# A change to a kernel

A Trainium2 kernel in Tile. Each change is traced through the code before it is run; then its result is given, and at the end why.

## The inputs

From the reference program:

~~~python
D_MODEL = 1024
BATCH = 1
SEQ = 256
DEPTH = 2
N_MIXERS = 2
N_EVEN = (DEPTH + 1) // 2
N_ODD = DEPTH // 2
ALPHA = (2.0 * DEPTH) ** 0.25
BETA_INIT = (8.0 * DEPTH) ** -0.25
LN_EPS = 1e-5
GDN_K_HEADS = 4
GDN_V_HEADS = 8
GDN_HEAD_K = 128
GDN_HEAD_V = 128
GDN_KDIM = GDN_K_HEADS * GDN_HEAD_K
GDN_VDIM = GDN_V_HEADS * GDN_HEAD_V
GDN_CONV = 4
GDN_CHUNK = 64
GDN_QKV = 2 * GDN_KDIM + GDN_VDIM
GDN_IN = GDN_QKV + GDN_VDIM + 2 * GDN_V_HEADS
GDN_EPS = 1e-6
SWA_Q_HEADS = 16
SWA_KV_HEADS = 2
SWA_GROUP = SWA_Q_HEADS // SWA_KV_HEADS
SWA_HEAD_DIM = 64
SWA_WINDOW = 128
SWA_BLOCK = 128
SWA_QDIM = SWA_Q_HEADS * SWA_HEAD_DIM
SWA_KVDIM = SWA_KV_HEADS * SWA_HEAD_DIM
SWA_IN = SWA_QDIM + 2 * SWA_KVDIM
REL_BUCKETS = 32
REL_MAX_DIST = 128
FFN_DIM = 2816
N_EXPERTS = 8
TOP_K = 2
EXPERT_DIM = 3584
kernel_name = 'hybrid_gdn_swa_moe_deepnorm'
~~~

The reference program's inputs, by name, type and shape:

~~~text
x: float32 [1, 256, 1024]
a_w_in: float32 [1, 1024, 3088]
a_conv_w: float32 [1, 4, 2048]
a_a_log: float32 [1, 8]
a_dt_bias: float32 [1, 8]
a_norm_w: float32 [1, 128]
a_w_out: float32 [1, 1024, 1024]
b_w_in: float32 [1, 1024, 1280]
b_b_in: float32 [1, 1280]
b_sinks: float32 [1, 16]
b_w_out: float32 [1, 1024, 1024]
rel_bias: float32 [32, 16]
ffn_w_gate: float32 [1, 1024, 2816]
ffn_w_up: float32 [1, 1024, 2816]
ffn_w_down: float32 [1, 2816, 1024]
moe_router: float32 [1, 1024, 8]
moe_w_gate: float32 [1, 8, 1024, 3584]
moe_w_up: float32 [1, 8, 1024, 3584]
moe_w_down: float32 [1, 8, 3584, 1024]
ln_g: float32 [2, 2, 1024]
ln_b: float32 [2, 2, 1024]
~~~

## The kernel

This version passes the check below. Parts that the changes do not touch are left out, as marked.

~~~python
import math
from contextlib import ExitStack
from itertools import chain, cycle
import concourse.bass as bass
import concourse.tile as tile
from concourse import mybir
from concourse._compat import with_exitstack
import concourse._compat as _compat
def _warn_once_fixed(msg, *args, **kwargs):
    pass
_compat.warn_once_per_call_stack = _warn_once_fixed
try:
# ... lines 13 to 22 left out
P = 128
D = 1024
T = 256
KC = D // P
# ... lines 27 to 30 left out
E = 8
NE = 8
# ... lines 33 to 39 left out
C_EX, C_SP, C_W = 896, 904, 906
SPARE = E * P
ROWS = SPARE + T
HALF = P // 2
PAD = 30
def constants():
    import numpy as np
    c = np.zeros((P, C_W + D), np.float32)
    i = np.arange(P)
    c[:, C_ID:C_ID + P] = np.eye(P)
    c[:, C_TRIU:C_TRIU + P] = i[:, None] <= i[None, :]
    c[:, C_TRIS:C_TRIS + P] = i[:, None] < i[None, :]
    c[:, C_IOTA:C_IOTA + P] = i[None, :]
    c[:, C_J:C_J + P] = np.eye(P)[:, ::-1]
    for n, b in enumerate((16, 32)):
        top = i[(i // b) % 2 == 0]
        c[:, C_MB + 64 * n:C_MB + 64 * (n + 1)] = i[:, None] // b == top[None, :] // b + 1
    c[:, C_EX:C_EX + E] = P * np.arange(E)[None, :]
    c[:, C_SP:C_SP + 2] = SPARE + i[:, None] + P * np.arange(2)[None, :]
    df = np.maximum(i, 1).astype(np.float32)
    large = 16 + (np.log(df / np.float32(16)) / np.float32(math.log(8.0)) * np.float32(16)).astype(np.int32)
    bucket = np.where(i < 16, i, np.minimum(large, 31))
    c[:32, C_OH:C_OH + P] = bucket[None, :] == np.arange(32)[:, None]
    return c
@with_exitstack
def kernel_body(ctx: ExitStack, tc: tile.TileContext, A, out):
    nc = tc.nc
    V, S, G, PE = nc.vector, nc.scalar, nc.gpsimd, nc.tensor
    small = ctx.enter_context(tc.tile_pool(name="small", bufs=2))
    small.tile([P, PAD], F32, name="pad", bufs=1)
    per = ctx.enter_context(tc.tile_pool(name="per", bufs=1))
    ps_pool = ctx.enter_context(tc.tile_pool(name="ps", bufs=1, space=bass.MemoryType.PSUM))
    ps_bufs = {"mm": 2, "tr": 2, "acc": 4}
    dram = ctx.enter_context(tc.tile_pool(name="dram", bufs=1, space=bass.MemoryType.DRAM))
    ring_a = ctx.enter_context(tc.tile_pool(name="ring_a", bufs=3))
    split = ctx.enter_context(tc.tile_pool(name="split", bufs=4))
    ident = per.tile([P, P], F32, name="ident")
    cst = per.tile([P, C_EX - P], F32, name="cst")
    def cs(c, n=P):
        return cst[:, c - P:c - P + n]
    triu, tris, iota, flip = cs(C_TRIU), cs(C_TRIS), cs(C_IOTA), cs(C_J)
    def bank(tag):
        return ps_pool.tile([P, 512], F32, name=tag, tag=tag, bufs=ps_bufs[tag])
    def mm(n=512):
        return bank("mm")[:, :n]
    def trb():
        return bank("tr")
    def accb():
        return bank("acc")
    def raw_in(pool, tag, **kw):
        return lambda: pool.tile([P, 2048], F32, name="raw", tag=tag, **kw)
    base = [raw_in(ring_a, "raw")] * 3
    raws = [cycle(base)]
    def more_ring(c, name, bufs, keep=()):
        pool = c.enter_context(tc.tile_pool(name=name, bufs=bufs))
        turns = base + [raw_in(pool, "raw")] * bufs + list(keep)
        def go():
            while True:
                turns.append(turns.pop(0))
                yield turns[-1]
        raws[0] = go()
        return turns
    quanta = [4]
    behind = [None]
    turn = [None]
    subs = []
    def unit(src, a, b, pieces=1):
        raw = next(raws[0])()
        n = a * b
        for c in range(pieces):
            w = slice(c * b // pieces, (c + 1) * b // pieces)
            nc.sync.dma_start(raw[:, :n].rearrange("p (a b) -> p a b", a=a)[:, :, w], src[:, :, w])
        hi = split.tile([P, 2048], F32R, name="hi", tag="hi")
        lo = split.tile([P, 2048], F32R, name="lo", tag="lo")
        nq = quanta[0]
        with ExitStack() as late:
            if behind[0] is not None:
                late.enter_context(tc.issue_after(behind[0].ins))
            for q in range(nq):
                c = slice(q * n // nq, (q + 1) * n // nq)
# ... lines 120 to 125 stand in the diff
            return [unit(v[:, 0:4, c0:c0 + n], 4, n), unit(v[:, 4:8, c0:c0 + n], 4, n)]
        return [unit(v[:, :, c0:c0 + n], 8, n)]
    def up(n=512):
        return accb()[:, :n]
    def mm3(ps, xh, xl, whs, first, last):
        n = len(whs)
        for k, (wh, _) in enumerate(whs):
            PE.matmul(ps, xh(k), wh, start=first and k == 0, stop=False)
            PE.matmul(ps, xl(k), wh, start=False, stop=False)
        for k, (_, wl) in enumerate(whs):
            PE.matmul(ps, xh(k), wl, start=False, stop=last and k == n - 1)
    def mm3_steps(ps, xh, xl, whs, first, last):
        n = len(whs)
        for k, (wh, _) in enumerate(whs):
            PE.matmul(ps, xh(k), wh, start=first and k == 0, stop=False)
            PE.matmul(ps, xl(k), wh, start=False, stop=False)
            yield
        for k, (_, wl) in enumerate(whs):
            turn[0] = PE.matmul(ps, xh(k), wl, start=False, stop=last and k == n - 1)
            if k % 2:
                yield
    def lin_steps(xT, us, ps, n, tb):
        per_u = KC // len(us)
        for u, (wh, wl) in enumerate(us):
            yield from mm3_steps(ps, lambda k: xT[0][:, u * per_u + k, tb * P:(tb + 1) * P],
                                 lambda k: xT[1][:, u * per_u + k, tb * P:(tb + 1) * P],
                                 [(wh[:, k, :], wl[:, k, :]) for k in range(per_u)],
                                 u == 0, u == len(us) - 1)
    def rows_steps(xT, us, ps, tb, u0, nu):
        for u, (wh, wl) in enumerate(us):
            for h in range(2):
                yield from mm3_steps(ps[h], lambda k: xT[0][:, 2 * (u0 + u) + k, tb * P:(tb + 1) * P],
                                     lambda k: xT[1][:, 2 * (u0 + u) + k, tb * P:(tb + 1) * P],
                                     [(wh[:, k, h * 512:(h + 1) * 512], wl[:, k, h * 512:(h + 1) * 512]) for k in range(2)],
                                     u0 + u == 0, u0 + u == nu - 1)
    def take(steps, n):
        for _ in range(n):
            if next(steps, 0) == 0:
                return
    def lin(xT, blocks, us, ps, order):
        for bi, tb in order:
            w, c0, n, bk = blocks[bi]
            if bi not in us:
                us[bi] = colunits(w, c0, n)
            if (bi, tb) not in ps:
                ps[bi, tb] = bk(n)
            per_u = KC // len(us[bi])
            for u, (wh, wl) in enumerate(us[bi]):
                mm3(ps[bi, tb], lambda k: xT[0][:, u * per_u + k, tb * P:(tb + 1) * P],
                    lambda k: xT[1][:, u * per_u + k, tb * P:(tb + 1) * P],
                    [(wh[:, k, :], wl[:, k, :]) for k in range(per_u)],
                    u == 0, u == len(us[bi]) - 1)
    def linear(xT, w, c0, n, bank=mm):
        us = colunits(w, c0, n)
        ps = [bank(n) for _ in range(2)]
        per_u = KC // len(us)
        for u, (wh, wl) in enumerate(us):
            for tb in range(2):
                mm3(ps[tb], lambda k: xT[0][:, u * per_u + k, tb * P:(tb + 1) * P],
                    lambda k: xT[1][:, u * per_u + k, tb * P:(tb + 1) * P],
                    [(wh[:, k, :], wl[:, k, :]) for k in range(per_u)],
                    u == 0, u == len(us) - 1)
        return ps
    def linear_rows(xT, w, nfc, done, tail, ahead=()):
        v = w.rearrange("(f p) n -> p f n", p=P)
        nu = nfc // 2
        ps = [[accb(), accb()] for _ in range(2)]
        def part(u, wts, tb):
            wh, wl = wts
            for h in range(2):
                mm3(ps[tb][h], lambda k: xT[0][:, 2 * u + k, tb * P:(tb + 1) * P],
                    lambda k: xT[1][:, 2 * u + k, tb * P:(tb + 1) * P],
                    [(wh[:, k, h * 512:(h + 1) * 512], wl[:, k, h * 512:(h + 1) * 512]) for k in range(2)],
                    u == 0, u == nu - 1)
        for u in range(nu - tail):
            wts = unit(v[:, 2 * u:2 * u + 2, :], 2, D)
            for tb in range(2):
                part(u, wts, tb)
        last = [unit(v[:, 2 * u:2 * u + 2, :], 2, D) for u in range(nu - tail, nu)]
        for tb in range(2):
            for n, wts in enumerate(last):
# ... lines 207 to 209 left out
            behind[0] = done(tb, ps[tb])
        ahead[1]()
    def split4(src, dst, tb, g):
# ... lines 213 to 216 left out
        hi = dst[0][:, 4 * g:4 * g + 4, tb * P:(tb + 1) * P]
        S.copy(hi, pv)
        V.tensor_sub(dst[1][:, 4 * g:4 * g + 4, tb * P:(tb + 1) * P], pv, hi.bitcast(F32))
# ... lines 220 to 222 left out
    def new_xT(name, t):
        return tuple(per.tile([P, KC, T], F32R, name=name + n, tag=t + n) for n in "hl")
# ... lines 225 to 227 left out
        V.tensor_scalar(t.bitcast(I32), a.bitcast(I32), 1, None, op0=OP.logical_shift_right)
# ... lines 229 to 238 left out
    def ln_params(n, queue=None):
        i, j = divmod(n, 2)
        gb = per.tile([P, 2, D], F32, name="lngb", tag="lngb")
        g, b = gb[:, 0], gb[:, 1]
        for t, w in ((g, "ln_g"), (b, "ln_b")):
            (queue or nc.sync).dma_start(t, A[w][i, j:j + 1, :].to_broadcast([P, D]))
        return g, b
    def layer_norm(xt, g, b):
# ... lines 247 to 255 left out
        for c in range(2):
            s = slice(c * 512, (c + 1) * 512)
            V.scalar_tensor_tensor(xt[:, s], xt[:, s], mv[:, 0:1], g[:, s], op0=OP.subtract, op1=OP.mult)
            last = V.scalar_tensor_tensor(xt[:, s], xt[:, s], rs, b[:, s], op0=OP.mult, op1=OP.add)
        return last
    def norm(lnp, name):
        def done(tb, ps):
            for h in range(2):
                s = slice(h * 512, (h + 1) * 512)
                V.scalar_tensor_tensor(x[tb][:, s], x[tb][:, s], ALPHA, ps[h], op0=OP.mult, op1=OP.add)
            last = layer_norm(x[tb], *lnp)
            return last
        return done
    def norm_and_split(lnp, dst, name):
        def done(tb, ps):
            last = norm(lnp, name)(tb, ps)
            splitT(x[tb], dst, tb)
            return last
        return done
    nc.scalar.dma_start(ident, A["consts"][:, 0:P])
    for tb in range(2):
        for h in range(2):
            nc.sync.dma_start(x[tb][:, h * 512:(h + 1) * 512], A["x"][0, tb * P:(tb + 1) * P, h * 512:(h + 1) * 512])
    gctx = ctx.enter_context(ExitStack())
    xT = new_xT("x0T", "A")
    for tb in range(2):
        splitT(x[tb], xT, tb)
    gp = gctx.enter_context(tc.tile_pool(name="gdn", bufs=1))
    tokp = gctx.enter_context(tc.tile_pool(name="tok", bufs=3))
    w_in = A["a_w_in"][0]
    def project(c0):
        ps = linear(xT, w_in, c0, 512)
        tk = tokp.tile([P, 2, 512], F32, name="tk", tag="tk", bufs=1)
        for tb in range(2):
            S.copy(tk[:, tb, :], ps[tb])
        return tk
    bar = tokp.tile([P, KC, 16], F32, name="bar", tag="db", bufs=2)
# ... lines 293 to 306 left out
    for tb in range(2):
# ... lines 308 to 310 left out
    bah = tokp.tile([P, KC, 16], F32R, name="bah", tag="es", bufs=2)
    bal = tokp.tile([P, KC, 16], F32R, name="bal", tag="es", bufs=2)
    S.copy(bah, bar)
    V.tensor_sub(bal, bar, bah.bitcast(F32))
    pba = accb()
    for n, (w_, x_) in enumerate(((bah, 0), (bah, 1), (bal, 0))):
        for k in range(KC):
            PE.matmul(pba[:16, :T], w_[:, k, :], xT[x_][:, k, :], start=n == 0 and k == 0, stop=n == 2 and k == KC - 1)
# ... lines 319 to 321 left out
    for tb in range(2):
# ... lines 323 to 345 left out
    S.activation(beta, beta, AF.Exp, scale=-1.0)
# ... lines 347 to 360 left out
    for tb in range(2):
# ... lines 362 to 369 left out
    for tb in range(2):
# ... lines 371 to 384 left out
    V.tensor_scalar(beta, beta, 1.0, None, op0=OP.add)
    V.reciprocal(beta, beta)
    def conv(tk, c0, dst):
        for pr in range(2):
# ... lines 389 to 393 left out
            for c in range(2):
                ch = c0 + 2 * pr + c
# ... lines 396 to 421 left out
    for tb in range(2):
        for q4 in range(2):
# ... lines 424 to 426 left out
            S.copy(EdT[:, tb, 4 * q4:4 * q4 + 4, :].rearrange("p h t -> p (h t)"), p)
# ... lines 428 to 439 left out
    for tb in range(2):
# ... lines 441 to 444 left out
    for tb in range(2):
        nc.sync.dma_start(A16[64 * tb:64 * tb + 64], blocks(dA, tb))
    for tb in range(2):
        for q4 in range(2):
# ... lines 449 to 451 left out
            S.copy(Up[:, tb, 4 * q4:4 * q4 + 4, :].rearrange("p h t -> p (h t)"), p)
# ... lines 453 to 458 left out
    for tb in range(2):
        nc.sync.dma_start(blocks(dD, tb), D16[64 * tb:64 * tb + 64])
    for tb in range(2):
# ... lines 462 to 470 left out
    def vhalf(half):
        tk = project(1024 + 512 * half)
        vT = tokp.tile([P, 4, T], F32, name="vT", tag="vT", bufs=1)
        conv(tk, 8 + 4 * half, lambda c: vT[:, c, :])
        for tb in range(2):
# ... lines 476 to 478 left out
            h0 = 4 * half
# ... lines 480 to 491 left out
    for tb in range(2):
# ... lines 493 to 499 left out
    def z_steps(half):
        us = colunits(w_in, 2048 + 512 * half, 512)
        ps = [mm() for _ in range(2)]
        for tb in range(2):
            yield from lin_steps(xT, us, ps[tb], 512, tb)
            zz = zs[:, tb, 4 * half:4 * half + 4, :]
# ... lines 506 to 517 left out
    def level(n, b, q):
# ... lines 519 to 523 left out
        if b < 64:
# ... lines 525 to 532 left out
            S.copy(db.rearrange("p h t -> p (h t)"), pt_)
# ... lines 534 to 538 left out
        else:
# ... lines 540 to 545 left out
            S.copy(qv(TT, q), pt_.rearrange("p (h t) -> p h t", h=4))
# ... lines 547 to 552 left out
    before = None
    for n, b in enumerate((16, 32, 64)):
        for q in quads:
            lv = level(n, b, q)
            next(lv)
            take(fill, ZN[0])
            if before is not None:
                next(before, None)
                take(fill, ZN[1])
            before = lv
    next(before, None)
# ... lines 564 to 575 left out
    def apply_T(tb, g4):
        pv = accb()
        for n, h in enumerate(h4(g4)):
            PE.matmul(pv[:, n * P:(n + 1) * P], TT[:, tb, h, :], ru[:, tb, h, :], start=True, stop=True)
        S.copy(vt[:, tb, 4 * g4:4 * g4 + 4, :], pv.rearrange("p (h t) -> p h t", h=4))
    def state(g4):
        pv = accb()
        for n, h in enumerate(h4(g4)):
            PE.matmul(pv[:, n * P:(n + 1) * P], kdec[:, h, :], vt[:, 0, h, :], start=True, stop=True)
        S.copy(S1[:, 4 * g4:4 * g4 + 4, :], pv.rearrange("p (h t) -> p h t", h=4))
# ... lines 586 to 596 left out
    def outputs(tb, g4):
        pv = accb()
        for n, h in enumerate(h4(g4)):
# ... lines 600 to 615 left out
        V.tensor_scalar(ms, ms, GDN_EPS, None, op0=OP.add)
# ... lines 617 to 640 left out
    lnp = ln_params(0)
# ... lines 642 to 644 left out
    us = {}
    def get(bi, *spec):
        def load():
            us[bi] = colunits(*spec)
        return load
    linear_rows(oTt, A["a_w_out"][0], KC, norm_and_split(lnp, xT, "x1"), 2, (get(0, fwg, 0, 512), get(1, fwu, 0, 512)))
    lnp = ln_params(1)
    H = 16
    with ExitStack() as fctx:
        more_ring(fctx, "ring_f", 2)
        fp = fctx.enter_context(tc.tile_pool(name="ffn", bufs=2))
        NF = FFN // P
        hT = tuple(fp.tile([P, NF, T], F32R, name=n, bufs=1) for n in ("hTh", "hTl"))
# ... lines 658 to 666 left out
        def hidden(pg, pu, tb, c0, n):
            f0, nf = c0 // P, n // P
            s = fp.tile([P, 512], F32, name="sg", tag="sg")
            S.activation(s[:, :n], pg, AF.Silu)
            V.tensor_mul(s[:, :n], s[:, :n], pu)
# ... lines 672 to 675 left out
            hi = hT[0][:, f0:f0 + nf, tb * P:(tb + 1) * P]
            with tc.issue_after(S.copy(hi, pv).ins):
# ... lines 678 to 680 left out
            V.tensor_sub(hT[1][:, f0:f0 + nf, tb * P:(tb + 1) * P], pv, hi.bitcast(F32))
        head = [(fwg, 0, 512, mm), (fwu, 0, 512, up)]
        ps = {}
        for tb in range(2):
            lin(xT, head, us, ps, [(0, tb), (1, tb)])
            hidden(ps[0, tb], ps[1, tb], tb, 0, 512)
        c0 = 512
        while c0 < FFN:
            n = min(512, FFN - c0)
            pg = linear(xT, fwg, c0, n)
            pu = linear(xT, fwu, c0, n, up)
            for tb in range(2):
                hidden(pg[tb], pu[tb], tb, c0, n)
            c0 += n
        xT = new_xT("x2T", "A")
        w_in = A["b_w_in"][0]
        us = {}
        linear_rows(hT, A["ffn_w_down"][0], NF, norm_and_split(lnp, xT, "x2"), 2,
                    (get(0, w_in, 1024, 256), get(1, w_in, 0, 512)))
    lnp = ln_params(2)
    rt = ctx.enter_context(tc.tile_pool(name="route", bufs=1))
    rw = rt.tile([P, KC, E], F32, name="rw")
    if "moe_router" in A:
        nc.gpsimd.dma_start(rw, A["moe_router"][0].rearrange("(k p) e -> p k e", p=P))
    with ExitStack() as actx:
        raws[0] = cycle(base)
        early = actx.enter_context(tc.tile_pool(name="att_in", bufs=1))
        ap_ = actx.enter_context(tc.tile_pool(name="att", bufs=1))
# ... lines 709 to 718 left out
        def kv_heads(pkv, tb):
# ... lines 720 to 729 left out
            S.copy(kT[:, :, (1 - tb) * P:(2 - tb) * P], p[:, :T].rearrange("p (k t) -> p k t", k=2))
            V.tensor_copy(vt[:, 1 - tb, :], p[:, T:T + P])
        def q_heads(pq, blk, tb):
# ... lines 733 to 737 left out
            S.copy(qT[:, 4 * blk:4 * blk + 4, tb * P:(tb + 1) * P], p.rearrange("p (c t) -> p c t", c=4))
# ... lines 739 to 741 left out
        def proj(bi, tb):
            p = mm(256) if bi == 0 else up()
            yield from lin_steps(xT, us[bi], p, 256 if bi == 0 else 512, tb)
# ... lines 745 to 751 left out
        def load_wo(n):
            for _ in range(n):
                u = len(wos)
                wos.append(unit(wo[:, 2 * u:2 * u + 2, :], 2, D))
# ... lines 756 to 762 left out
        class Unit:
            def __init__(self, g, u, s):
# ... lines 765 to 767 left out
                self.hs = slice(self.hl[0], self.hl[-1] + 1, 2)
                self.hg = slice(8 * g.gk + self.hl[0], 8 * g.gk + self.hl[-1] + 1, 2)
            def scores(self):
                g, s, hs, hg = self.g, self.s, self.hs, self.hg
                pss = mm()
                for n, h in enumerate(self.hl):
# ... lines 774 to 781 left out
                for n, h in enumerate(self.hl):
                    S.activation(sc[:, n], sc[:, n], AF.Exp, bias=g.mn[:, h:h + 1], scale=-1.0,
                                 accum_out=g.den[:, h:h + 1])
            def turn(self):
# ... lines 786 to 791 left out
                (S.copy if self.s == 0 else V.tensor_copy)(self.pt, p.rearrange("p (n t) -> p n t", n=4))
            def values(self):
                g = self.g
                if g.po is None:
                    g.po = accb()
                for n, h in enumerate(self.hl):
# ... lines 798 to 803 left out
        class Group:
# ... lines 805 to 811 left out
            def finish(self):
                hg = slice(8 * self.gk, 8 * self.gk + 8)
# ... lines 814 to 851 left out
        us[2] = colunits(w_in, 512, 512)
# ... lines 853 to 864 left out
    x3T = per.tile([P, KC, T], F32, name="x3T", tag="Ah")
    onesP = rt.tile([P, P], F32, name="onesP")
    G.memset(onesP, 1.0)
    before = rt.tile([P, E, E], F32, name="before")
    G.memset(before, 1.0)
    G.affine_select(before, before, [[1, E], [-1, E]], OP.is_gt, 0.0, base=0, channel_multiplier=0)
    sel, gate, pos, rank = (rt.tile([P, 2, E], F32, name=n) for n in ("sel", "gate", "pos", "rank"))
    def logits(tb):
        for g in range(2):
# ... lines 874 to 876 left out
            S.copy(x3T[:, 4 * g:4 * g + 4, tb * P:(tb + 1) * P], p.rearrange("p (c t) -> p c t", c=4))
        plg = mm(E)
        for k in range(KC):
            done = PE.matmul(plg, x3T[:, k, tb * P:(tb + 1) * P], rw[:, k, :], start=k == 0, stop=k == KC - 1)
        return plg, done
    def route(tb, plg, done):
# ... lines 883 to 887 left out
        V.tensor_tensor(eq_, lo_, le, op=OP.is_equal)
        V.tensor_tensor(gt_, lo_, le, op=OP.is_gt)
# ... lines 890 to 894 left out
        with tc.issue_after(done.ins):
# ... lines 896 to 902 left out
    def gates(tb, lg):
        mx1 = rt.tile([P, 1], F32, name="mx%d" % tb)
        V.tensor_reduce(mx1, lg, axis=AX.X, op=OP.max)
        gs = gate[:, tb]
        V.tensor_scalar(gs, lg, mx1, None, op0=OP.subtract)
# ... lines 908 to 910 left out
        V.tensor_reduce(gden, gs, axis=AX.X, op=OP.add)
        V.reciprocal(gden, gden)
        V.tensor_scalar(gs, gs, gden, None, op0=OP.mult)
    norm(lnp, "x3")(0, pso[0])
    for _ in out_rows(1, 0, 4):
        pass
    with tc.issue_after(turn[0].ins):
        lg0 = logits(0)
    with tc.issue_after(norm(lnp, "x3")(1, pso[1]).ins):
        lg1 = logits(1)
        lgs = [route(0, *lg0), route(1, *lg1)]
    wg_, wu_, wd_ = A["moe_w_gate"][0], A["moe_w_up"][0], A["moe_w_down"][0]
# ... lines 923 to 929 left out
    def places():
# ... lines 931 to 934 left out
        G.tensor_scalar(val, pos, float(P), None, op0=OP.is_ge)
# ... lines 936 to 938 left out
        for j in range(2):
            G.tensor_scalar(one, rank, float(j), None, op0=OP.is_equal)
            for src, dst in ((row, key), (gate, gat2)):
# ... lines 942 to 945 left out
        return bass.IndirectOffsetOnAxis(ap=keyi[:, j, tb:tb + 1], axis=0)
    with ExitStack() as mctx:
        ylng = [raw_in(per, t) for t in ("Bh", "lngb")]
        turns = more_ring(mctx, "ring_m", 2, [raw_in(per, t) for t in ("Al", "Bl", "Ah")] + ylng)
        mp = mctx.enter_context(tc.tile_pool(name="moe", bufs=2))
        Pe = {}
        xr = {}
        def onehot(e, halves=False):
            Pe[e] = mp.tile([P, 2, P], F32, name="Pe", tag="Pe", bufs=1)
            with ExitStack() as late:
                if e:
                    late.enter_context(tc.issue_after(subs[-1].ins))
                for tb in range(2):
                    placed = V.tensor_scalar(Pe[e][:, tb, :], iota, pos[:, tb, e:e + 1], sel[:, tb, e:e + 1],
                                             op0=OP.is_equal, op1=OP.mult)
                if halves:
                    p2 = rt.tile([P, 2], F32, name="p2")
                    V.tensor_scalar(p2[:, 0:1], cnts[:, e:e + 1], float(HALF), float(T), op0=OP.is_gt, op1=OP.mult)
                    V.tensor_scalar(p2, pos[:, :, e], p2[:, 0:1], float(HALF), op0=OP.add, op1=OP.add)
                    half = mp.tile([P, P], F32, name="half", tag="low")
                    for tb in range(2):
                        V.tensor_scalar(half[:, :P], iota, p2[:, tb:tb + 1], sel[:, tb, e:e + 1],
                                        op0=OP.is_equal, op1=OP.mult)
                        V.tensor_add(Pe[e][:, tb, :], Pe[e][:, tb, :], half[:, :P])
            return placed
        def packed(both, p, hi):
            v = both.rearrange("p (k l c) -> p k l c", l=2, c=HALF)
            p, hi = (t.rearrange("p (k c) -> p k c", c=P)[:, :, :HALF] for t in (p, hi))
            S.copy(v[:, :, 0], p)
            V.tensor_sub(v[:, :, 1], p, hi.bitcast(F32))
        def fetch(e):
            xr[e] = per.tile([P, D], F32, name="xr", tag="x0")
            nc.gpsimd.dma_start(xr[e], xs[e * P:(e + 1) * P])
        def gather(e):
            xg = mp.tile([P, 2, KC, P], F32R, name="xg", tag="xg")
            xp[e] = mp.tile([P, KC * P], F32R, name="xp", tag="xp") if e else None
            pg = [accb() if e == 0 else None for _ in range(2)]
            def pick(k, tb):
                PE.matmul(pg[k // 4][:, (k % 4) * P:(k % 4 + 1) * P], x[tb][:, k * P:(k + 1) * P], Pe[e][:, tb, :],
                          start=tb == 0 and k % 4 == 0, stop=tb == 1 and k % 4 == 3)
            if e == 0:
                for k in range(KC):
                    pick(k, 0)
            for g in range(2):
                p = pg[g] if e == 0 else trb()
                for k in range(4 * g, 4 * g + 4):
                    if e == 0:
                        pick(k, 1)
                    else:
                        PE.transpose(p[:, k % 4 * P:(k % 4 + 1) * P], xr[e][:, k * P:(k + 1) * P], ident)
                hi, lo = (xg[:, n, 4 * g:4 * g + 4, :].rearrange("p a c -> p (a c)") for n in range(2))
                S.copy(hi, p)
                V.tensor_sub(lo, p, hi.bitcast(F32))
                if e:
                    packed(xp[e][:, 512 * g:512 * (g + 1)], p, hi)
            return xg
        xg, xp = {}, {}
        placed = onehot(0)
        xg[0] = gather(0)
        pcn = trb()
        for tb in range(2):
            PE.matmul(pcn[:, :E], onesP, sel[:, tb, :], start=tb == 0, stop=tb == 1)
        V.tensor_reduce(cnt, pcn[:, :E], axis=AX.X, op=OP.max)
        V.tensor_copy(cnti, cnt[0:1, :])
        cnts = rt.tile([P, E], F32, name="cnts")
        V.tensor_copy(cnts, pcn[:, :E])
        cntsi = rt.tile([1, E], I32, name="cntsi")
        V.tensor_copy(cntsi, cnts[0:1, :])
        fold = mp.tile([P, P], F32R, name="fold", bufs=1)
        G.memset(fold.bitcast(F32), 0.0)
        S.copy(fold[:, :HALF], ident[:, HALF:])
        with tc.issue_after(placed.ins):
            for tb in range(2):
                gates(tb, lgs[tb])
            places()
        for j in range(2):
            for tb in range(2):
                nc.gpsimd.indirect_dma_start(out=xs[:, :], out_offset=at(j, tb), in_=x[tb][:, :], in_offset=None)
        for tb in range(2):
            nc.gpsimd.dma_start(x3d[tb * P:(tb + 1) * P], x[tb])
# ... lines 1026 to 1032 stand in the diff
            if e not in flags:
                flags[e] = nc.values_load(cntsi[0:1, e:e + 1], engines=(mybir.EngineType.PE,), min_val=0, max_val=T)
            with tc.If(flags[e] > HALF) as c:
                heavy()
            with c.Else():
                light()
        def addlow(ps, low):
            PE.matmul(ps, fold, low, start=False, stop=True, skip_group_check=True)
        def low(ps):
            t = mp.tile([P, 512], F32R, name="low", tag="low")
            S.copy(t, ps)
            return t
        def mm2(ps, x, k0, ws, first, last):
            n = len(ws[0])
            for i, w in enumerate(ws[0] + ws[1]):
                PE.matmul(ps, x[:, (k0 + i % n) * P:(k0 + i % n + 1) * P], w, start=first and i == 0, stop=last and i == 2 * n - 1)
        def gateup(e, us, p, then=lambda: None):
            x = xg[e].rearrange("p l k c -> p l (k c)")
            def heavy():
                for u, (wh, wl) in enumerate(us):
                    mm3(p, lambda k: x[:, 0, (4 * u + k) * P:(4 * u + k + 1) * P],
                        lambda k: x[:, 1, (4 * u + k) * P:(4 * u + k + 1) * P],
                        [(wh[:, k, :], wl[:, k, :]) for k in range(4)], u == 0, u == 1)
            def light():
                for u, ws in enumerate(us):
                    mm2(p, xp[e], 4 * u, [[w[:, k, :] for k in range(4)] for w in ws], u == 0, u == 1)
                then()
            arms(e, heavy, light)
        def down(e, b, hT, us, then=lambda: None):
            if b == 0:
                acc[e] = [accb() for _ in range(2)]
            def heavy():
                for u, (wh, wl) in enumerate(us):
                    for h in range(2):
                        mm3(acc[e][h], lambda k: hT[0][:, 0, (2 * u + k) * P:(2 * u + k + 1) * P],
                            lambda k: hT[0][:, 1, (2 * u + k) * P:(2 * u + k + 1) * P],
                            [(wh[:, k, h * 512:(h + 1) * 512], wl[:, k, h * 512:(h + 1) * 512]) for k in range(2)],
                            b == 0 and u == 0, b == NB - 1 and u == 1)
            def light():
                for u, ws in enumerate(us):
                    for h in range(2):
                        mm2(acc[e][h], hT[1], 2 * u, [[w[:, k, h * 512:(h + 1) * 512] for k in range(2)] for w in ws],
                            b == 0 and u == 0, b == NB - 1 and u == 1)
                then()
            arms(e, heavy, light)
        def turned(s, e):
            p = trb()
            for f in range(4):
                PE.transpose(p[:, f * P:(f + 1) * P], s[:, f * P:(f + 1) * P], ident)
            hT = mp.tile([P, 2, 512], F32R, name="hT", tag="hT")
            hp = mp.tile([P, 512], F32R, name="hp", tag="hp") if e else None
            S.copy(hT[:, 0], p)
            V.tensor_sub(hT[:, 1], p, hT[:, 0].bitcast(F32))
            if e:
                packed(hp, p, hT[:, 0])
            return hT, hp
        def keep(e):
            yt = per.tile([P, D], F32, name="yt", tag="x1")
            lows = [low(a) for a in acc[e]]
            yield
            if e:
                arms(e, lambda: None, lambda: [addlow(acc[e][h], lows[h]) for h in range(2)])
            for h in range(2):
                S.copy(yt[:, h * 512:(h + 1) * 512], acc[e][h])
            nc.gpsimd.dma_start(ys_[e * P:(e + 1) * P], yt)
        def finish(e):
            PT = mp.tile([P, T], F32R, name="PT", bufs=1)
            p = trb()
            for tb in range(2):
                PE.transpose(p[:, tb * P:(tb + 1) * P], Pe[e][:, tb, :], ident)
            S.copy(PT, p[:, :T])
            for h in range(2):
                yh = mp.tile([P, 512], F32R, name="yh", tag="msg")
                yl = mp.tile([P, 512], F32R, name="yl", tag="low")
                S.copy(yh, acc[e][h])
                V.tensor_sub(yl, acc[e][h], yh.bitcast(F32))
                for tb in range(2):
                    p = trb()
                    PE.matmul(p, PT[:, tb * P:(tb + 1) * P], yh, start=True, stop=False)
                    PE.matmul(p, PT[:, tb * P:(tb + 1) * P], yl, start=False, stop=True)
                    ys = y[tb][:, h * 512:(h + 1) * 512]
                    V.scalar_tensor_tensor(ys, p, gate[:, tb, e:e + 1], ys, op0=OP.mult, op1=OP.add)
        def collect(j, tb):
            yt = per.tile([P, D], F32, name="yt", tag="x%d" % tb)
# ... lines 1117 to 1201 stand in the diff
        with tc.For_i(0, E, 1) as ei, ExitStack() as octx:
            op_ = octx.enter_context(tc.tile_pool(name="over", bufs=1))
            pse = op_.tile([P, 3, 2], F32, name="pse")
            for n, t in enumerate((pos, sel, gate)):
                V.tensor_copy(pse[:, n, :], t[:, :, bass.ds(ei, 1)].rearrange("p t e -> p (t e)"))
            V.tensor_scalar(pse[:, 0, :], pse[:, 0, :], -float(P), None, op0=OP.add)
            P2 = op_.tile([P, 2, P], F32, name="P2")
            for tb in range(2):
                V.tensor_scalar(P2[:, tb, :], iota, pse[:, 0, tb:tb + 1], pse[:, 1, tb:tb + 1],
                                op0=OP.is_equal, op1=OP.mult)
            xo = [op_.tile([P, D], F32, name="xo%d" % tb) for tb in range(2)]
            for tb in range(2):
                nc.sync.dma_start(xo[tb], x3d[tb * P:(tb + 1) * P])
            xg2 = op_.tile([P, KC, P], F32, name="xg2")
            for k4 in range(2):
                p = trb()
                for kk in range(4):
                    k = 4 * k4 + kk
                    for tb in range(2):
                        PE.matmul(p[:, kk * P:(kk + 1) * P], xo[tb][:, k * P:(k + 1) * P], P2[:, tb, :],
                                  start=tb == 0, stop=tb == 1)
                S.copy(xg2[:, 4 * k4:4 * k4 + 4, :].rearrange("p a c -> p (a c)"), p)
            ya = [accb() for _ in range(2)]
            for b in range(NB):
                ps = []
                for n, w in enumerate((wg_, wu_)):
                    wt = op_.tile([P, KC, 512], F32, name="wt", tag="wt", bufs=2)
                    nc.sync.dma_start(wt, w[bass.ds(ei, 1)].rearrange("e (k p) n -> p (e k) n", p=P)[:, :, 512 * b:512 * (b + 1)])
                    p = mm()
                    for k in range(KC):
                        PE.matmul(p, xg2[:, k, :], wt[:, k, :], start=k == 0, stop=k == KC - 1)
                    ps.append(p)
                s_ = op_.tile([P, 512], F32, name="os", tag="os", bufs=2)
                S.activation(s_, ps[0], AF.Silu)
                V.tensor_mul(s_, s_, ps[1])
                p = trb()
                for f in range(4):
                    PE.transpose(p[:, f * P:(f + 1) * P], s_[:, f * P:(f + 1) * P], ident)
                h2 = op_.tile([P, 512], F32, name="h2", tag="h2", bufs=2)
                S.copy(h2, p)
                wt = op_.tile([P, 4, D], F32, name="wt2", tag="wt", bufs=2)
                nc.sync.dma_start(wt, wd_[bass.ds(ei, 1)].rearrange("e (k p) n -> p (e k) n", p=P)[:, 4 * b:4 * b + 4, :])
                for h in range(2):
                    for f in range(4):
                        PE.matmul(ya[h], h2[:, f * P:(f + 1) * P], wt[:, f, h * 512:(h + 1) * 512],
                                  start=b == 0 and f == 0, stop=b == NB - 1 and f == 3)
            p = trb()
            for tb in range(2):
                PE.transpose(p[:, tb * P:(tb + 1) * P], P2[:, tb, :], ident)
            PT2 = op_.tile([P, T], F32, name="PT2")
            S.copy(PT2, p[:, :T])
            y2 = op_.tile([P, D], F32, name="y2")
            for h in range(2):
                S.copy(y2[:, h * 512:(h + 1) * 512], ya[h])
                for tb in range(2):
                    p = trb()
                    PE.matmul(p, PT2[:, tb * P:(tb + 1) * P], y2[:, h * 512:(h + 1) * 512], start=True, stop=True)
                    ys = y[tb][:, h * 512:(h + 1) * 512]
                    V.scalar_tensor_tensor(ys, p, pse[:, 2, tb:tb + 1], ys, op0=OP.mult, op1=OP.add)
    g, b = lnp
    mv = small.tile([P, 2, 2], F32, name="fin_mv")
    for tb in range(2):
        st = small.tile([P, 2, 6], F32, name="ln_st")
        for h in range(2):
            V.bn_stats(st[:, h, :], y[tb][:, h * 512:(h + 1) * 512])
        V.bn_aggr(mv[:, tb, :], st)
    ve, rs = (small.tile([P, 2], F32, name="fin_" + n) for n in ("ve", "rs"))
    V.tensor_scalar(ve, mv[:, :, 1], LN_EPS, None, op0=OP.add)
    rsqrt(rs, ve, [P, 2])
    for i in range(4):
        tb, s = i // 2, slice(i % 2 * 512, (i % 2 + 1) * 512)
        ys = y[tb][:, s]
        V.scalar_tensor_tensor(ys, ys, mv[:, tb, 0:1], g[:, s], op0=OP.subtract, op1=OP.mult)
        V.scalar_tensor_tensor(ys, ys, rs[:, tb:tb + 1], b[:, s], op0=OP.mult, op1=OP.add)
        (nc.sync if i % 2 else nc.scalar).dma_start(out[0, tb * P:(tb + 1) * P, s], ys)
_INS = ["x", "a_w_in", "a_conv_w", "a_a_log", "a_dt_bias", "a_norm_w", "a_w_out", "b_w_in", "b_b_in", "b_sinks",
        "b_w_out", "rel_bias", "ffn_w_gate", "ffn_w_up", "ffn_w_down", "moe_router", "moe_w_gate", "moe_w_up",
        "moe_w_down", "ln_g", "ln_b"]
def kernel(**inputs):
    import numpy as _np
# ... lines 1282 to 1285 left out
    for name in _INS + ["consts"]:
        a = constants() if name == "consts" else _np.ascontiguousarray(inputs[name])
        arrays["in_%s_dram" % name] = a
        A[name] = nc.dram_tensor("in_%s_dram" % name, a.shape, mybir.dt.from_np(a.dtype), kind="ExternalInput").ap()
# ... lines 1290 to 1294 left out
~~~

## The check

Each version is built for the chip and then run in the instruction-level simulator with its race detector on. The run must end, and the outputs must be finite and agree with the reference within bounds. A version can fail by a data race, a semaphore race, a deadlock, NaN or inf, wrong values, a read of memory that it has not written, or a refusal by the build. The simulator fills memory that was never written with NaN and refuses most reads of bytes that still belong to an earlier tile. Tile gives a tile its slot at its first write; tiles of one tag take their slots in the order in which the code first writes them, while other ready work may be reordered; a deadlock over slots is found when the kernel is built. The race detector takes semaphore waits and drains, with what follows from them, as order. Queue order serves between TensorE's matmuls and transposes, except in the row-tile case below; on another engine it does not order a compute instruction's write after an earlier compute instruction's read, whatever the distance. It also counts as data races, when nothing orders them, two engines on one PSUM bank and 32-partition quadrant, reads included; two matmuls from different row tiles of one tiling mode into one bank and quadrant; and two Pool instructions in which different Q7 cores both read or both write the same 16 partitions, the cores being counted from each operand's start partition. A wait on an engine's compute instruction covers its earlier compute instructions. Most reads of SBUF or PSUM bytes last written under another tensor's name are refused, padding included.

## Change 1, to the kernel above

~~~diff
--- before.py
+++ after.py
@@ -120,6 +120,31 @@
                 S.copy(hi[:, c], raw[:, c])
                 subs.append(V.tensor_sub(lo[:, c], raw[:, c], hi[:, c].bitcast(F32)))
         return (hi[:, :n].rearrange("p (a b) -> p a b", a=a), lo[:, :n].rearrange("p (a b) -> p a b", a=a))
+    def wide(w, c0):
+        out = []
+        for k in range(0, KC, 2):
+            raw = next(raws[0])().rearrange("p (a b) -> p a b", a=2)
+            nc.sync.dma_start(raw, w.rearrange("(k p) n -> p k n", p=P)[:, k:k + 2, c0:c0 + 1024])
+            out.append(raw)
+        return out
+    def halves(tiles, half):
+        us = []
+        for u in range(2):
+            hi = split.tile([P, 2048], F32R, name="hi", tag="hi")
+            lo = split.tile([P, 2048], F32R, name="lo", tag="lo")
+            ws = [t.rearrange("p (a b) -> p a b", a=4) for t in (hi, lo)]
+            with ExitStack() as late:
+                if behind[0] is not None:
+                    late.enter_context(tc.issue_after(behind[0].ins))
+                nq = quanta[0]
+                for q in range(nq):
+                    a = slice(4 * q // nq, 4 * (q + 1) // nq)
+                    raw = tiles[2 * u + 2 * q // nq][:, :, 512 * half:512 * (half + 1)]
+                    raw = raw[:, 4 * q // nq % 2:4 * q // nq % 2 + 4 // nq]
+                    S.copy(ws[0][:, a], raw)
+                    subs.append(V.tensor_sub(ws[1][:, a], raw, ws[0][:, a].bitcast(F32)))
+            us.append(tuple(ws))
+        return us
     def colunits(w, c0, n):
         v = w.rearrange("(k p) n -> p k n", p=P)
         if n == 512:
@@ -1026,7 +1051,6 @@
         NB = EF // 512
         acc, flags = {}, {}
         y = []
-        quanta[0] = 2
         def arms(e, heavy, light):
             if e == 0:
                 return heavy()
@@ -1117,85 +1141,96 @@
             nc.gpsimd.indirect_dma_start(out=yt[:, :], out_offset=None, in_=ys_[:, :], in_offset=at(j, tb))
             yield
             V.scalar_tensor_tensor(y[tb], yt, gat2[:, j, tb:tb + 1], y[tb], op0=OP.mult, op1=OP.add)
-        stages = []
+        stages, before_ = [], []
         for e in range(NE):
-            for b in range(NB):
-                stages += [("gate", e, b), ("up", e, b)]
-                if (e, b) != (0, 0):
-                    stages.append(("down",) + ((e, b - 1) if b else (e - 1, NB - 1)))
-        stages.append(("down", NE - 1, NB - 1))
+            for bs in ((0, 1), (2, 3), (4, 5), (6,)):
+                stages += [(what, e, b) for what in ("gate", "up") for b in bs]
+                stages += [("down",) + d for d in before_]
+                stages.append(("held", e, bs[-1]))
+                before_ = [(e, b) for b in bs]
+        stages += [("down",) + d for d in before_]
         def loads(what, e, b):
             if what == "down":
                 behind[0] = None
                 v = wd_[e].rearrange("(f p) n -> p f n", p=P)
                 return [unit(v[:, 4 * b + 2 * u:4 * b + 2 * u + 2, :], 2, D) for u in range(2)]
-            behind[0] = placed if e == 0 and (b == 1 or (b == 0 and what == "up")) else None
-            return colunits((wg_ if what == "gate" else wu_)[e], 512 * b, 512)
-        hT, held, late, pg, pu, lg_, lu_, s_, kept = {}, None, [], None, None, None, None, None, None
-        ready = {0: loads(*stages[0])}
-        for n, (what, e, b) in enumerate(stages):
-            if n + 1 < len(stages):
-                ready[n + 1] = loads(*stages[n + 1])
-            us = ready.pop(n)
+            w = (wg_ if what == "gate" else wu_)[e]
+            behind[0] = placed if (e, b) == (0, 1) or (e, b, what) == (0, 0, "up") else None
+            if b == NB - 1:
+                return colunits(w, 512 * b, 512)
+            if b % 2 == 0:
+                wides[what] = wide(w, 512 * b)
+            return halves(wides[what], b % 2)
+        work = [s for s in stages if s[0] != "held"]
+        nexts = iter(work[1:])
+        wides, hT, held, mine, late, kept = {}, {}, [], {}, [], None
+        ready = {work[0]: loads(*work[0])}
+        def turn_one():
+            e, b, s = held.pop(0)
+            hT[e, b] = turned(s, e)
+        for what, e, b in stages:
+            if what != "held":
+                nxt = next(nexts, None)
+                if (e, b, what) == (0, 3, "gate"):
+                    quanta[0] = 2
+                if nxt:
+                    ready[nxt] = loads(*nxt)
+                us = ready.pop((what, e, b))
             if what == "gate":
                 pg = mm()
                 gateup(e, us, pg)
-                if held is not None:
-                    hT[held[:2]] = turned(held[2], held[0])
-                    held = None
-                if e:
-                    lg_ = low(pg)
-                if kept is not None and (e, b) == (kept[0] + 1, 1):
+                if held:
+                    turn_one()
+                mine[b] = [pg, low(pg) if e else None]
+                if kept is not None and (e, b) == (kept[0] + 1, 2):
                     next(kept[1], None)
                     kept = None
             elif what == "up":
                 pu = up()
+                pg, lg_ = mine[b]
                 gateup(e, us, pu, lambda: addlow(pg, lg_))
+                if held:
+                    turn_one()
                 s_ = mp.tile([P, 512], F32, name="msg", tag="msg")
                 S.activation(s_, pg, AF.Silu)
-                if e:
-                    lu_ = low(pu)
-                if (e, b) == (0, 0):
-                    V.tensor_mul(s_, s_, pu)
-                    held = (e, b, s_)
+                mine[b] = [pu, low(pu) if e else None, s_]
                 if b == 1 and e + 1 < NE:
                     fetch(e + 1)
                 if b == 3 and e + 1 < NE:
                     xg[e + 1] = gather(e + 1)
-            else:
-                last = n + 1 == len(stages)
-                now = stages[n - 1][1]
-                if last:
-                    hT[held[:2]] = turned(held[2], held[0])
-                down(e, b, hT.pop((e, b)), us, (lambda: addlow(pu, lu_)) if now == e and not last else lambda: None)
-                if last:
-                    break
-                if now != e:
-                    arms(now, lambda: None, lambda: addlow(pu, lu_))
-                V.tensor_mul(s_, s_, pu)
-                held = stages[n - 1][1:] + (s_,)
-                if b == NB - 1:
-                    kept = (e, keep(e))
-                    next(kept[1])
-                if (now, b) == (NE - 2, 5):
+            elif what == "held":
+                for b in sorted(mine):
+                    pu, lu_, s_ = mine.pop(b)
+                    if e:
+                        arms(e, lambda: None, lambda: addlow(pu, lu_))
+                    V.tensor_mul(s_, s_, pu)
+                    held.append((e, b, s_))
+                if (e, b) == (NE - 1, NB - 1):
+                    turn_one()
+                if (e, b) == (NE - 2, NB - 1):
                     turns.remove(ylng[0])
                     yy = per.tile([P, 2, D], F32, name="y", tag="Bh")
                     for tb in range(2):
                         y.append(yy[:, tb])
                         nc.gpsimd.dma_start(y[tb], x3d[tb * P:(tb + 1) * P])
                         G.tensor_scalar(y[tb], y[tb], ALPHA, None, op0=OP.mult)
-                if (now, b) == (NE - 1, 1):
-                    turns.remove(ylng[1])
-                    lnp = ln_params(3, nc.gpsimd)
-                if now == NE - 1 and b in (1, 3, 5):
+                if e == NE - 1 and b > 1:
                     with tc.issue_after(subs[-1].ins):
                         for c in late:
                             next(c, None)
-                    late = [collect(b // 2, tb) for tb in range(2)] if b < 5 else []
+                    late = [collect(b // 2 - 1, tb) for tb in range(2)] if b < NB - 1 else []
                     for c in late:
                         next(c)
-                if (now, b) == (NE - 1, 4):
-                    onehot(now, True)
+                if (e, b) == (NE - 1, 1):
+                    turns.remove(ylng[1])
+                    lnp = ln_params(3, nc.gpsimd)
+                if (e, b) == (NE - 1, 5):
+                    onehot(e, True)
+            else:
+                down(e, b, hT.pop((e, b)), us)
+                if b == NB - 1 and e < NE - 1:
+                    kept = (e, keep(e))
+                    next(kept[1])
         finish(NE - 1)
     cv = nc.values_load(cnti[0:1, 0:1], min_val=0, max_val=T)
     with tc.If(cv > P):
~~~

### Trace

1. Hunks in order.
 - New `wide`: four raws of `[P, 2, 1024]`, each filled by one sync DMA, taken from the ten-entry `turns` ring.
 - New `halves`: fills tags `hi`/`lo` of `split` (4 slots each) from those raws.
 - `quanta[0] = 2` moves from before the expert loop to stage ("gate", 0, 3).
 - The stage list becomes blocks in pairs (0,1), (2,3), (4,5), (6,): gates, ups, downs of the preceding pair, then a "held" stage.
 - `loads` uses `wide`/`halves` for b < 6 and `colunits` for b = 6. `ready` is keyed by stage.
 - The loop body changes the lifetimes of PSUM `mm` (2), `acc` (4), `tr` (2) and of SBUF `low`, `msg`, `hT`, `hp` (2 each). The `collect`, `y` and `ln_params(3)` points move.

2. Indices of `wide`. Column starts are 0, 1024 and 2048, so the last column is 3071; b = 6 takes 3072..3583 of EXPERT_DIM 3584. Tile i holds k = 2i and 2i+1, and 2 x 1024 fills the 2048-element raw exactly.

3. Indices of `halves`. With nq = 4: `a` is q..q+1, the tile is 2u + (2q)//4, and the inner row is q % 2 with length 1. For u = 1, q = 3 that is tile 3, row 1, so k = 7, stored at position 3 of unit 1. With nq = 2: two rows each, tile 2u + q, rows 0..2. Every element of `hi` and `lo` is written before use. Both forms agree with `wh[:, k, :]` and `xp[e]` offset `4 * u`. Operands are SBUF fp32 into F32R on ScalarE and VectorE, as in `unit`, so they are legal.

4. Can a wide raw be overwritten before its second half is read? The second half is loaded for the next work stage, and no `next(raws[0])` lies between. Work order gate 0, gate 1, up 0 keeps four raws live out of ten (eight at the end). `turns.remove(ylng[0])` at ("held", 6, 6) comes after gate (7,0) was loaded, so a live raw may sit in tag `Bh`. The new `yy` then gets its slot only once that raw's readers are finished. Those readers need splits freed by earlier PE work, not anything of Pool's. The same holds for `lngb` at (7,1).

5. Loading order. `ready[work[0]]` is loaded after `wides` is bound, then one stage ahead; held stages do not advance `nexts`. Keys are unique and each pop follows its load. Each stage uses two `hi`/`lo` pairs, so the current and next stages fill the four slots.

6. PSUM `mm`: gates 0 and 1 take both banks. Each is last read by `S.activation(s_, pg, AF.Silu)` in its up stage, before gate 2 needs a bank.

7. PSUM `acc`, first trip e = 0: pu0, pu1; held frees both; pu2, pu3 plus `acc[0]` at down (0,0) make four. Middle trip e = 1: pu0, pu1 and `acc[0]` make four. Held (1,1) frees two, and `next(kept[1])` at gate (1,2) copies `acc[0]` out. Then pu2, pu3 and `acc[1]` make four again. For (6,) only one pu is live. At e = 7 `keep` is skipped and `finish` reads `acc[7]` after the appended down (7,6).

8. `msg` and the turns. s0, s1 are appended at held and turned one each in gates 2 and 3, before up 2 needs a slot. At b = 6, s4 is turned in gate 6 and s5 in up 6 ahead of the `s_` tile. s6 is turned in the next expert's gate 0, or for e = 7 in held itself. So `hT.pop` always finds its key: (6,6) at gate (7,0), (7,6) at held (7,6). At most two `hT` are live.

9. `low`, two slots, e ≥ 1. Order: lg0, lg1, lu0, lu1, then the two lows of `keep(e-1)`, then lg2, lg3. lu0 takes lg0's slot after `addlow(pg, lg_)` inside up 0; lu1 takes lg1's.

10. Suspicion: is the first low of `keep` stuck, since down (e-1,6) comes before the held stage that reads lu0 and lu1? The order is written as blocked copy first, releasing If second. The releasing `arms(e, lambda: None, lambda: addlow(pu, lu_))` reads only lu0, pu0, `fold` and the flag. It needs neither the keep copies nor `acc[e-1]`, so it is ready work and can run first; then the low gets the slot. The `keep` tiles stay in tag order. This leaves a dependence graph without a cycle.

11. The same question for lg2: for e ≥ 2 its slot comes from the If of `next(kept[1])`, written after `mine[b] = [pg, low(pg) ...]`. That If needs the two lows, already placed, `acc[e-1]`, `fold` and the flag. The earlier version also wrote `lg_ = low(pg)` at gate (e,1) before that If, with both slots full. The graph is again acyclic.

12. Accumulation bits. The addlow calls target banks in which no other start occurs between the group and the addition: pg0 and pg1 have separate banks, as do pu0 and pu1. The Trainium skill's PSUM page says a matmul without `first_mm` adds where the bit is set, and the light arm set the whole 512 columns. Heavy arms add nothing. In held the addition precedes `V.tensor_mul(s_, s_, pu)`, and in up it precedes Silu.

13. Fetch and gather. Fetch stays at up 1, gather at up 3; `x0` then passes to `collect`. Row output of expert 6 is written at gate (7,2); `collect(0, tb)` begins at held (7,3), later. Held 5 finishes it and starts `collect(1, tb)`; held 6 finishes that. Both use `y`, made at held (6,6). The key computation is partly left out, but `collect` still follows all seven `keep` calls.

14. `onehot(7, True)` at held (7,5): `half` takes a `low` slot after lu4 and lu5 are consumed. Its edge goes to the `subs[-1]` of gate (7,6), whose splits are freed by down (7,2), so there is no cycle. `Pe[7]` is complete before `finish`.

15. No new tile sizes or pools are added, so space is unchanged; `lnp` for the end is set at held (7,1). The riskiest access is the low copy of `keep` into slots still held by lu0 and lu1; the independent If `arms(e, lambda: None, lambda: addlow(pu, lu_))` closes it. No fault was found; the forecast is a pass, with slot scheduling around the Ifs as the remaining risk.

Verdict before the run: it passes the check (chance of passing: 80 in 100).

### Result

The version passed the check. It also gave the right result on a Trainium2 chip.

## Why change 1 passed

A near version produced NaN or inf:

~~~text
NonfiniteError: ys_968 has 5120 nan elements, 3.90625% of the runs that the gather moves
~~~

From that version to this one:

~~~diff
--- before.py
+++ after.py
@@ -1215,9 +1215,9 @@
                         nc.gpsimd.dma_start(y[tb], x3d[tb * P:(tb + 1) * P])
                         G.tensor_scalar(y[tb], y[tb], ALPHA, None, op0=OP.mult)
-                if e == NE - 1 and b < NB - 1:
+                if e == NE - 1 and b > 1:
                     with tc.issue_after(subs[-1].ins):
                         for c in late:
                             next(c, None)
-                    late = [collect(b // 2, tb) for tb in range(2)] if b < 5 else []
+                    late = [collect(b // 2 - 1, tb) for tb in range(2)] if b < NB - 1 else []
                     for c in late:
                         next(c)
~~~

The easiest place to break is the gather of expert rows in `collect`. It reads `ys_`, and expert 6's rows reach `ys_` only when `next(kept[1], None)` runs at stage ("gate", 7, 2), since the condition is `(e, b) == (kept[0] + 1, 2)`. A read traced before that write has no write to wait for.

This version has `if e == NE - 1 and b > 1` and `collect(b // 2 - 1, tb)`. The first gathers are therefore traced at ("held", 7, 3), after the store, and b = 5 starts j = 1. Held 6 completes the last pair.

The near version had `b < NB - 1` and `collect(b // 2, tb)`. At ("held", 7, 1) it traced `collect(0, tb)` before ("gate", 7, 2), so expert 6's rows were still unwritten. The message gives 5120 NaN elements: 5 rows of 1024. Of the 128 x 1024 elements moved, that is 3.90625%. That these five are expert 6's rows is likely; the message names only `ys_968`.

The deciding rule is trace order in the code, and the message confirms the unwritten rows. The other risk, `keep`'s `low` copies written before the Ifs that release both slots, holds because those Ifs need neither copy; the build accepted it.

The trace in hindsight. The forecast was right. Step 13 decided it: it placed expert 6's store at gate (7,2) and `collect(0, tb)` at held (7,3), exactly the order that the near version broke. Steps 10 and 11 rested on Tile scheduling a later ready If ahead of a blocked copy; the pass settles that for this build. Step 13 also leaned on the key computation, which is partly left out, and step 15 named the `low` slots rather than the gather as the riskiest access.

To carry over. When the stages of a software-pipelined loop are regrouped, recheck each indirect gather against the last delayed store into the DRAM buffer it reads: the gather must be traced after that store, here after gate (7,2).
